# Moving the doubled rope tables into the opening block and retuning the emission delays of the small projections, indexer and pairs

A Trainium2 kernel in Tile, reviewed for correctness before it was run.

## The reference

~~~python
import jax, jax.numpy as jnp
from jax import lax
import numpy as np
D_MODEL = 1024
BATCH = 1
SEQ = 512
DEPTH = 2
HEAD_DIM = 64
BLOCK_Q = 128
ROPE_THETA = 10000.0
EPS = 1e-6
N_BRANCH = 3
FOX_HEADS = 8
FOX_WIDTH = FOX_HEADS * HEAD_DIM
DSA_HEADS = 8
DSA_WIDTH = DSA_HEADS * HEAD_DIM
DSA_KV_RANK = 128
IDX_HEADS = 8
IDX_DIM = 64
DSA_TOPK_MAX = 256
SB_HEADS = 8
SB_WIDTH = SB_HEADS * HEAD_DIM
IN_SIZES = (FOX_WIDTH, FOX_WIDTH, FOX_WIDTH, FOX_HEADS, FOX_WIDTH,
            DSA_WIDTH, DSA_KV_RANK, IDX_HEADS * IDX_DIM, IDX_DIM, IDX_HEADS, DSA_WIDTH,
            SB_WIDTH, SB_WIDTH, SB_WIDTH, SB_WIDTH,
            N_BRANCH * D_MODEL)
N_IN = sum(IN_SIZES)
kernel_name = "hybrid_fox_dsa_stickbreak_gated_block"
def rms_norm(x, g):
    x32 = x.astype(jnp.float32)
    y = x32 * lax.rsqrt(jnp.mean(x32 * x32, axis=-1, keepdims=True) + EPS)
    return (y * g.astype(jnp.float32)).astype(x.dtype)
def rope(x, positions):
    half = x.shape[-1] // 2
    inv_freq = ROPE_THETA ** (-jnp.arange(half, dtype=jnp.float32) / half)
    ang = positions.astype(jnp.float32)[..., None] * inv_freq
    if x.ndim == 4:
        ang = ang[:, :, None, :]
    cos, sin = jnp.cos(ang), jnp.sin(ang)
    x32 = x.astype(jnp.float32)
    x1, x2 = x32[..., :half], x32[..., half:]
    return jnp.concatenate([x1 * cos - x2 * sin, x2 * cos + x1 * sin], axis=-1).astype(x.dtype)
def fox_attention(q, k, v, log_f):
    S, d = q.shape[1], q.shape[3]
    scale = d ** -0.5
    F = jnp.cumsum(log_f, axis=1).transpose(0, 2, 1)
    outs = []
    for i in range(S // BLOCK_Q):
        q0, q1 = i * BLOCK_Q, (i + 1) * BLOCK_Q
        s = jnp.einsum('bqhd,bkhd->bhqk', q[:, q0:q1], k[:, :q1]).astype(jnp.float32) * scale
        bias = F[:, :, q0:q1, None] - F[:, :, None, :q1]
        mask = jnp.arange(q0, q1)[:, None] >= jnp.arange(q1)[None, :]
        p = jax.nn.softmax(jnp.where(mask, s + bias, -jnp.inf), axis=-1)
        outs.append(jnp.einsum('bhqk,bkhd->bqhd', p.astype(v.dtype), v[:, :q1]))
    return jnp.concatenate(outs, axis=1)
def dsa_attention(q, k, v, iq, ik, iw, k_top):
    S, d = q.shape[1], q.shape[3]
    scale = d ** -0.5
    idx_scale = IDX_DIM ** -0.5
    gather = jax.vmap(lambda a, i: a[i])
    outs = []
    for i in range(S // BLOCK_Q):
        q0, q1 = i * BLOCK_Q, (i + 1) * BLOCK_Q
        kend = max(q1, k_top)
        qpos = jnp.arange(q0, q1)
        si = jnp.einsum('bqhd,bkd->bqhk', iq[:, q0:q1], ik[:, :kend]).astype(jnp.float32) * idx_scale
        score = jnp.einsum('bqhk,bqh->bqk', jax.nn.relu(si), iw[:, q0:q1].astype(jnp.float32))
        score = jnp.where(jnp.arange(kend)[None, None, :] <= qpos[None, :, None], score, -jnp.inf)
        _, sel = lax.top_k(score, k_top)
        valid = sel <= qpos[None, :, None]
        k_sel = gather(k, sel)
        v_sel = gather(v, sel)
        s = jnp.einsum('bqhd,bqkd->bqhk', q[:, q0:q1], k_sel).astype(jnp.float32) * scale
        p = jax.nn.softmax(jnp.where(valid[:, :, None, :], s, -jnp.inf), axis=-1)
        outs.append(jnp.einsum('bqhk,bqkd->bqhd', p.astype(v.dtype), v_sel))
    return jnp.concatenate(outs, axis=1)
def stick_breaking_attention(q, k, v):
    S, d = q.shape[1], q.shape[3]
    scale = d ** -0.5
    outs = []
    for i in range(S // BLOCK_Q):
        q0, q1 = i * BLOCK_Q, (i + 1) * BLOCK_Q
        z = jnp.einsum('bqhd,bkhd->bhqk', q[:, q0:q1], k[:, :q1]).astype(jnp.float32) * scale
        mask = jnp.arange(q0, q1)[:, None] > jnp.arange(q1)[None, :]
        log_1m = jnp.where(mask, jax.nn.log_sigmoid(-z), 0.0)
        between = lax.cumsum(log_1m, axis=3, reverse=True) - log_1m
        a = jnp.where(mask, jnp.exp(jax.nn.log_sigmoid(z) + between), 0.0)
        outs.append(jnp.einsum('bhqk,bkhd->bqhd', a.astype(v.dtype), v[:, :q1]))
    return jnp.concatenate(outs, axis=1)
def mixer_layer(x, c, positions, w_ada, b_ada, g_norm, w_in, b_fgt, g_kv, w_kv_up,
                w_br_fox, w_br_dsa, w_br_sb, w_out):
    B, S, _ = x.shape
    k_top = min(DSA_TOPK_MAX, S // 4)
    mod = jax.nn.silu(c) @ w_ada + b_ada
    shift, scale, gate = jnp.split(mod, 3, axis=-1)
    h = rms_norm(x, g_norm) * (1.0 + scale[:, None, :]) + shift[:, None, :]
    z = h @ w_in
    points = [int(p) for p in np.cumsum(IN_SIZES)[:-1]]
    (fq, fk, fv, ff, fg,
     dq, dckv, diq, dik, diw, dg,
     sq, sk, sv, sg, merge) = jnp.split(z, points, axis=-1)
    heads = lambda t, n: t.reshape(B, S, n, HEAD_DIM)
    log_f = jax.nn.log_sigmoid((ff + b_fgt).astype(jnp.float32))
    y_fox = fox_attention(heads(fq, FOX_HEADS), heads(fk, FOX_HEADS), heads(fv, FOX_HEADS), log_f)
    y_fox = y_fox.reshape(B, S, FOX_WIDTH) * jax.nn.silu(fg)
    kv = rms_norm(dckv, g_kv) @ w_kv_up
    dk, dv = kv[..., :HEAD_DIM], kv[..., HEAD_DIM:]
    q_d = rope(heads(dq, DSA_HEADS), positions)
    dk = rope(dk, positions)
    iq = rope(diq.reshape(B, S, IDX_HEADS, IDX_DIM), positions)
    ik = rope(dik, positions)
    iw = diw * (IDX_HEADS ** -0.5)
    y_dsa = dsa_attention(q_d, dk, dv, iq, ik, iw, k_top)
    y_dsa = y_dsa.reshape(B, S, DSA_WIDTH) * jax.nn.silu(dg)
    y_sb = stick_breaking_attention(heads(sq, SB_HEADS), heads(sk, SB_HEADS), heads(sv, SB_HEADS))
    y_sb = y_sb.reshape(B, S, SB_WIDTH) * jax.nn.silu(sg)
    m_fox, m_dsa, m_sb = jnp.split(jax.nn.sigmoid(merge), N_BRANCH, axis=-1)
    mixed = m_fox * (y_fox @ w_br_fox) + m_dsa * (y_dsa @ w_br_dsa) + m_sb * (y_sb @ w_br_sb)
    return x + gate[:, None, :] * (mixed @ w_out)
def setup_inputs(seed: int = 0) -> dict:
    key = jax.random.key(seed)
    ks = jax.random.split(key, 16)
    nrm = lambda k, shape, s: jax.random.normal(k, shape, jnp.float32) * s
    D = D_MODEL
    x = nrm(ks[0], (BATCH, SEQ, D), 1.0)
    c = nrm(ks[1], (BATCH, D), 1.0)
    offsets = jax.random.randint(ks[2], (BATCH, 1), 0, SEQ, dtype=jnp.int32)
    positions = jnp.arange(SEQ, dtype=jnp.int32)[None, :] + offsets
    return {
        "x": x,
        "c": c,
        "positions": positions,
        "w_ada": nrm(ks[3], (DEPTH, D, 3 * D), 0.5 * D ** -0.5),
        "b_ada": nrm(ks[4], (DEPTH, 3 * D), 0.02),
        "g_norm": 1.0 + nrm(ks[5], (DEPTH, D), 0.02),
        "w_in": nrm(ks[6], (DEPTH, D, N_IN), D ** -0.5),
        "b_fgt": 2.0 + nrm(ks[7], (DEPTH, FOX_HEADS), 0.5),
        "g_kv": 1.0 + nrm(ks[8], (DEPTH, DSA_KV_RANK), 0.02),
        "w_kv_up": nrm(ks[9], (DEPTH, DSA_KV_RANK, 2 * HEAD_DIM), DSA_KV_RANK ** -0.5),
        "w_br_fox": nrm(ks[10], (DEPTH, FOX_WIDTH, D), FOX_WIDTH ** -0.5),
        "w_br_dsa": nrm(ks[11], (DEPTH, DSA_WIDTH, D), DSA_WIDTH ** -0.5),
        "w_br_sb": nrm(ks[12], (DEPTH, SB_WIDTH, D), SB_WIDTH ** -0.5),
        "w_out": nrm(ks[13], (DEPTH, D, D), D ** -0.5),
        "g_final": 1.0 + nrm(ks[14], (D,), 0.02),
    }
def reference(x, c, positions, w_ada, b_ada, g_norm, w_in, b_fgt, g_kv, w_kv_up,
              w_br_fox, w_br_dsa, w_br_sb, w_out, g_final):
    for l in range(DEPTH):
        x = mixer_layer(x, c, positions, w_ada[l], b_ada[l], g_norm[l], w_in[l], b_fgt[l],
                        g_kv[l], w_kv_up[l], w_br_fox[l], w_br_dsa[l], w_br_sb[l], w_out[l])
    return rms_norm(x, g_final)
_drawn_inputs = setup_inputs
def setup_inputs(seed=0):
    import zlib
    import numpy as np
    out = dict(_drawn_inputs(seed))
    spreads = {}
    factors = {'b_ada': 4.034, 'g_norm': 8.0, 'b_fgt': 2.985, 'g_kv': 8.0, 'g_final': 2.876}
    for name, (base, spread) in spreads.items():
        noise = np.random.default_rng([zlib.crc32(name.encode()), seed]).standard_normal(out[name].shape)
        drawn = base * np.exp(spread * noise) if base else spread * noise
        out[name] = __import__('jax').numpy.asarray(drawn.astype(out[name].dtype))
    for name, factor in factors.items():
        out[name] = (out[name] * factor).astype(out[name].dtype)
    return out
~~~

## The kernel before

This version passed the check below.

Parts that the change does not touch are left out, as marked.

~~~python
from contextlib import ExitStack
from collections import deque
from itertools import chain
import numpy as np
import concourse.bass as bass
import concourse.tile as tile
from concourse import mybir
from concourse.masks import make_identity
from concourse._compat import with_exitstack
F32 = mybir.dt.float32
F32R = mybir.dt.float32r
I32 = mybir.dt.int32
AF = mybir.ActivationFunctionType
ALU = mybir.AluOpType
P = 128
D = 1024
S = 512
KC = D // P
NB = S // P
NH = 8
HD = 64
DEPTH = 2
EPS = 1e-6
BIG = 1.0e30
SENT = -2.0e38
NEG = -3.0e38
O_FQ, O_FK, O_FV, O_FF, O_FG = 0, 512, 1024, 1536, 1544
O_DQ, O_DCKV, O_DIQ, O_DIK, O_DG = 2056, 2568, 2696, 3208, 3280
O_SQ, O_SK, O_SV, O_SG, O_MERGE = 3792, 4304, 4816, 5328, 5840
NSM = 208
class Trunk:
    def __init__(self, ctx, tc, args):
# ... lines 33 to 35 left out
        self.sb = ctx.enter_context(tc.tile_pool(name="sb", bufs=1))
        self.pp = ctx.enter_context(tc.tile_pool(name="pp", bufs=1, space=bass.MemoryType.PSUM))
        self.dr = ctx.enter_context(tc.tile_pool(name="dr", bufs=1, space=bass.MemoryType.DRAM))
# ... lines 39 to 43 left out
    def t(self, shape, dt, tag, bufs=1):
        self.n += 1
        return self.sb.tile(shape, dt, tag=tag, name=f"{tag}_{self.n}", bufs=bufs)
    def ps(self, tag, shape=(P, 512)):
        self.n += 1
        bufs = {"g": 3, "t": 4, "a": 1}[tag]
        return self.pp.tile(list(shape), F32, tag="p" + tag, name=f"p{tag}_{self.n}", bufs=bufs)
    def mm(self, o, s, m, first, last):
        self.now += int(np.prod(m.shape[1:])) / 2400.0
        self.nc.tensor.matmul(o, s, m, start=first, stop=last, skip_group_check=True)
    def tp(self, o, i, n=P):
        self.now += 0.109
        self.nc.tensor.transpose(o, i, self.ident[:n, :n])
    def mark(self, key, us=0.0):
        self.ready[key] = self.now + us
    def has(self, *key):
# ... lines 60 to 94 left out
    def lo(self, out, in_, hi, scale=None):
        if scale is None:
            self.nc.vector.tensor_tensor(out, in_, hi.bitcast(F32), ALU.subtract)
        else:
            self.nc.vector.scalar_tensor_tensor(out, in_, scale, hi.bitcast(F32), ALU.mult, ALU.subtract)
    def load(self, src, kc):
        raw = self.t([P, 1024], F32, "raw", 3)
        n = src.shape[1]
        v = raw[:, : kc * n].rearrange("p (k n) -> p k n", k=kc)
        self.nc.sync.dma_start(v, src.rearrange("(k p) n -> p k n", p=P))
        return v
    def split(self, v):
# ... lines 107 to 122 left out
    def gemm_b(self, ps, ws, n, tbs, ks=range(KC)):
        for i, tb in enumerate(tbs):
            sl = slice(tb * P, tb * P + P)
            o = ps[:, i * n:(i + 1) * n]
            for k in ks:
# ... lines 128 to 161 left out
    def forget_bias(self):
        self.bf = []
        for l in range(DEPTH):
            b = self.t([NH, 1], F32, f"bf{l}")
            self.nc.sync.dma_start(b, self.a["b_fgt"][l, :].unsqueeze(1))
            self.bf.append(b)
    def load_params(self):
        nc, a = self.nc, self.a
        row = lambda ap: ap.rearrange("(k p) -> k p", p=P)
        self.raw_c = self.t([8, P], F32, "tmp", 2)
        nc.scalar.dma_start(self.raw_c, row(a["c"][0]))
        self.raw_prm = self.t([72, P], F32, "tmp", 2)
        nc.scalar.dma_start(self.raw_prm[0:16, :], a["g_norm"].rearrange("l (k p) -> (l k) p", p=P))
        nc.scalar.dma_start(self.raw_prm[16:64, :], a["b_ada"].rearrange("l (k p) -> (l k) p", p=P))
        nc.scalar.dma_start(self.raw_prm[64:72, :], row(a["g_final"]))
    def condition(self):
        nc = self.nc
        self.prm_ps = self.ps("a")
        self.tp(self.prm_ps[:, :8], self.raw_c, 8)
        self.prm = self.t([P, 80], F32, "prm")
        nc.vector.tensor_copy(self.prm[:, 0:8], self.prm_ps[:, 0:8])
# ... lines 183 to 187 left out
    def params(self):
        self.tp(self.prm_ps[:, 8:80], self.raw_prm, 72)
        self.nc.vector.tensor_copy(self.prm[:, 8:80], self.prm_ps[:, 8:80])
    def load_positions(self):
        self.pi = self.t([P, NB, 2], I32, "pi")
        self.nc.sync.dma_start(self.pi, self.a["positions"][0].bitcast(I32).rearrange("(b p t) -> p b t", p=P, t=2))
    def rope_tables(self):
        nc = self.nc
        pf = self.t([P, NB], F32, "pf")
        nc.vector.tensor_copy(pf, self.pi[:, :, 0])
        half = HD // 2
        freq = np.float32(10000.0) ** (-(np.arange(half, dtype=np.float32) / np.float32(half)))
        fr = self.t([P, half], F32, "fr")
        for j in range(half):
            nc.gpsimd.memset(fr[:, j:j + 1], float(freq[j]))
        self.C = self.t([P, NB, HD], F32, "ropeC")
        self.Sg = self.t([P, NB, HD], F32, "ropeS")
        sh = [P, NB, half]
        ang = self.t([P, S], F32, "rq", 2)[:, :NB * half].rearrange("p (n f) -> p n f", n=NB)
        nc.vector.tensor_tensor(ang, pf.unsqueeze(2).to_broadcast(sh), fr.unsqueeze(1).to_broadcast(sh), ALU.mult)
        two_pi = 2.0 * np.pi
        c1 = 6.28125
# ... lines 210 to 212 left out
        pim = float(np.nextafter(np.float32(np.pi), np.float32(0)))
        for quarter, dst, neg in ((0.25, self.C, 0), (0.0, self.Sg, 1)):
            k = self.t(sh, F32, "rt1")
            r = self.t(sh, F32, "rt2")
# ... lines 217 to 222 left out
            nc.vector.tensor_scalar(r, r, -pim, None, ALU.max)
            nc.scalar.activation(dst[:, :, half:], r, AF.Sin)
            nc.vector.tensor_scalar(dst[:, :, :half], dst[:, :, half:], -1.0 if neg else 1.0, None, ALU.mult)
    def ada_sum(self, acc, v, j, k, k0=0):
        nc = self.nc
# ... lines 228 to 245 left out
    def ada(self, l, part, out, gap):
        out[part] = m = self.t([P, 8], F32, f"mod{part}", 2)
        for b in range(4):
            acc = self.t([P, 256], F32, "ada")
            for q in range(2):
                src = self.a["w_ada"][l, q * 512:(q + 1) * 512, part * D + b * 256:part * D + b * 256 + 256]
                v = self.load(src, 4)
                for j in range(4):
                    self.ada_sum(acc, v, j, 4 * q + j)
                yield gap
            yield from self.bank(1.0)
            self.ada_end(l, part, b, 256, acc, m, "t")
        self.mark(("ada", l, part), 2.0)
    def rstd(self, out, ssq, n):
        nc = self.nc
        nc.vector.tensor_scalar(out, ssq, 1.0 / n, EPS, ALU.mult, ALU.add)
        nc.gpsimd.tensor_tensor(out, out, self.mhalf[:, :out.shape[1]], ALU.pow)
    def load_x(self):
        xt = []
        for j in range(2):
            v = self.t([P, 2, D], F32, "vs", 2)
            self.nc.sync.dma_start(v, self.a["x"][0, j * 256:(j + 1) * 256, :].rearrange("(t p) d -> p t d", p=P))
            xt.append(v)
        return xt
    def spill(self, xc, k0):
# ... lines 271 to 273 left out
    def rows(self, r, tag, tbs):
        rb = self.ps(tag)
        for i, tb in enumerate(tbs):
            self.tp(rb[:, i * P:(i + 1) * P], r[:, tb:tb + 1].to_broadcast([P, P]))
        return rb
    def h(self):
# ... lines 280 to 295 left out
    def rope(self, outs, x, cb, sb):
        nc = self.nc
        _, n, _ = x.shape
        sw = lambda v: v.rearrange("p n (t f) -> p n t f", t=2)
        t1 = self.t([P, n, HD], F32, "rt1")
        t2 = self.t([P, n, HD], F32, "rt2")
        nc.vector.tensor_tensor(t1, x, cb, ALU.mult)
        nc.vector.tensor_tensor(sw(t2), sw(x)[:, :, ::-1, :], sw(sb), ALU.mult)
        for o in outs:
            nc.vector.tensor_tensor(o, t1, t2, ALU.add)
    def stack_q(self, qs, srcs, scale):
        half = (slice(0, 64), slice(64, 128))
        for i, (q, s) in enumerate(zip(qs, srcs)):
            a = half[i % 2]
            self.hi(q[a, :], s[a, :], scale)
        for i, (q, s) in enumerate(zip(qs, srcs)):
            a, b = half[i % 2], half[1 - i % 2]
            self.lo(q[b, :], s[a, :], q[a, :], scale)
    def stack_k(self, src, tags=(("kh", 5), ("kl", 5))):
        pt = self.ps("t")
        for tb in range(NB):
            self.tp(pt[:, tb * P:(tb + 1) * P], src[:, tb, :])
        kh, kl = [self.t([P, S], F32R, *x) for x in tags]
        self.hi(kh, pt)
        self.lo(kl, pt, kh)
        return kh, kl
    def small_raw(self, l, j):
        raw = self.t([P, 4, NSM], F32, "raw", 3)
        for dst, col, n in ((0, O_DCKV, 128), (128, O_DIK, 72), (200, O_FF, 8)):
            self.nc.sync.dma_start(raw[:, :, dst:dst + n],
                                   self.a["w_in"][l, j * 512:(j + 1) * 512, col:col + n].rearrange("(k p) n -> p k n", p=P))
        return raw
    def small_load(self, l, j):
        return self.split(self.small_raw(l, j))
    def small_take(self, sms, ps):
        sms.append(self.t([P, 2, NSM], F32, "tm", 2))
        self.nc.scalar.copy(sms[-1], ps[:, :2 * NSM].rearrange("p (t n) -> p t n", t=2))
    def small_post(self, l, sms):
# ... lines 334 to 340 left out
        gkv = self.t([P, 256], F32, "ada")[:, :P]
        nc.sync.dma_start(gkv, self.a["g_kv"][l:l + 1, :].to_broadcast([P, P]))
        sm = [sms[tb // 2][:, tb % 2, :] for tb in range(NB)]
        ssq = self.t([P, NB], F32, "ssq", 2)
        for tb in range(NB):
            junk = self.t([P, P], F32, "rt1")
            self.pin(nc.scalar.activation(junk, sm[tb][:, 0:P], AF.Square, accum_out=ssq[:, tb:tb + 1]))
        r = self.t([P, NB], F32, "rstd", 2)
        self.rstd(r, ssq, P)
        kn = self.t([P, NB, P], F32, "tmp", 2)
        for tb in range(NB):
            nc.vector.scalar_tensor_tensor(kn[:, tb, :], sm[tb][:, 0:P], r[:, tb:tb + 1], gkv, ALU.mult, ALU.mult)
        ik = self.t([P, NB, P], F32, "tmp", 2)
        for u in range(2):
            v = ik[:, 2 * u:2 * u + 2, :]
            self.rope([v[:, :, 0:64], v[:, :, 64:128]], sms[u][:, :, 128:192],
                      self.C[:, 2 * u:2 * u + 2, :], self.Sg[:, 2 * u:2 * u + 2, :])
        iw = self.t([P, NB, NH], F32, "iw")
        for u in range(2):
            nc.vector.tensor_scalar(iw[:, 2 * u:2 * u + 2, :], sms[u][:, :, 192:200], float(NH ** -0.5), float(HD ** -0.5),
                                    ALU.mult, ALU.mult)
        self.iw = iw
        yield 8.0
        pt = self.ps("t")
        for tb in range(NB):
            self.tp(pt[:, tb * P:(tb + 1) * P], kn[:, tb, :])
        nh = self.t([P, S], F32R, "y", 8)
        nl = self.t([P, S], F32R, "y", 8)
        self.hi(nh, pt)
        self.lo(nl, pt, nh)
        pt = self.ps("t")
        for tb in range(NB):
            self.tp(pt[:NH, tb * P:(tb + 1) * P], sm[tb][:, 200:208])
        z = self.t([NH, S], F32, "fm", 2)
        w = self.t([NH, S], F32, "fm", 2)
        self.pin(nc.scalar.activation(z, pt[:NH, :], AF.Identity, bias=self.bf[l]))
        nc.scalar.activation(w, z, AF.Abs)
        nc.scalar.activation(w, w, AF.Sigmoid)
        nc.scalar.activation(w, w, AF.Ln)
        nc.vector.scalar_tensor_tensor(z, z, 0.0, w, ALU.min, ALU.add)
        nc.vector.tensor_tensor_scan(w, z, z, 0.0, ALU.add, ALU.bypass)
        self.frow = []
        for j in range(2):
            fr = self.t([P, S], F32, "mix", 8)
            nc.scalar.dma_start(fr[0:P:32, :], w[4 * j:4 * j + 4, :])
            self.frow.append(fr)
        yield 3.0
        self.ik = self.stack_k(ik, (("y", 8), ("y", 8)))
        self.mark(("ik", l), 3.0)
        ps = self.ps("a")
        for tb in range(NB):
            s = slice(tb * P, tb * P + P)
            for i, (x, y) in enumerate(((nh, wh), (nh, wl), (nl, wh))):
                self.mm(ps[:, s], x[:, s], y, i == 0, i == 2)
        kv = ps.rearrange("p (t c) -> p t c", t=NB)
        dv = self.t([P, NB, 192], F32R, "dvs")
        self.hi(dv[:, :, 0:64], kv[:, :, 64:128])
        self.hi(dv[:, :, 128:192], kv[:, :, 64:128])
        self.lo(dv[:, :, 64:128], kv[:, :, 64:128], dv[:, :, 0:64])
        self.dv = dv
        dk = self.t([P, NB, P], F32, "tmp", 2)
        self.rope([dk[:, :, 0:64], dk[:, :, 64:128]], kv[:, :, 0:64], self.C, self.Sg)
        yield 5.0
        yield from self.bank(3.0)
        self.dk = self.stack_k(dk)
    def turn_tables(self):
        self.CT, self.ST = [self.t([P, S], F32, n) for n in ("ropeCT", "ropeST")]
        for src, dst in ((self.C, self.CT), (self.Sg, self.ST)):
            pt = self.ps("t")
            both = self.t([P, NB, 2, HD], F32, "tmp", 2)
            self.nc.vector.tensor_copy(both, src.unsqueeze(2).to_broadcast([P, NB, 2, HD]))
            for tb in range(NB):
                self.tp(pt[:, tb * P:(tb + 1) * P], both[:, tb, :, :].rearrange("p a d -> p (a d)"))
            self.nc.vector.tensor_copy(dst, pt)
    def rope_pair(self, ps, ts, scale, qs):
        nc = self.nc
        n = ts.stop - ts.start
        ps = ps[:, ts]
        t1 = self.t([P, S], F32, "rq", 2)[:, :n]
        t2 = self.t([P, S], F32, "rq", 2)[:, :n]
        for j in range(4):
            nc.scalar.copy(t2[32 * j:32 * j + 32, :], ps[32 * (j ^ 1):32 * (j ^ 1) + 32, :])
        nc.vector.tensor_tensor(t1, ps, self.CT[:, ts], ALU.mult)
        nc.vector.tensor_tensor(t2, t2, self.ST[:, ts], ALU.mult)
        nc.vector.tensor_tensor(t1, t1, t2, ALU.add)
        q = [self.t([P, S], F32R, "qst", 6)[:, :n] for _ in range(2)]
        self.stack_q(q, (t1, t1), scale)
        qs += q
    def rope_q(self, l, col, ts, scale, qs, key, tag="g"):
        for j in range(2):
            w = self.a_unit(l, col + j * P)
            ps = self.ps("g" if j else tag)
            yield from self.gemm_a(ps, w, self.h(), range(KC), ts)
            self.rope_pair(ps, ts, scale, qs)
        self.mark(key, 8.0)
    def indexer(self, l, iqs):
        nc = self.nc
        self.score = [None] + [self.t([P, (b + 1) * P], F32, f"score{b}") for b in range(1, NB)]
        yield self.has("ik", l)
        kh, kl = self.ik
        for h in range(NH):
            if h % 4 == 0:
                yield self.has("iq", l, h // 4)
            q = iqs[h // 4][h % 4]
            for b in range(1, NB):
                n = (b + 1) * P
                yield from self.bank(T_HOLD)
                ps = self.ps("t")
                st = q[:, (b - 1) * P:b * P]
                self.mm(ps[:, :n], st, kh[:, :n], True, False)
                self.mm(ps[:, :n], st, kl[:, :n], False, True)
                r = self.t([P, 512], F32, "tmp", 2)
                nc.scalar.activation(r[:, :n], ps[:, :n], AF.Relu)
                s = self.score[b]
                w = self.iw[:, b, h:h + 1]
                if h == 0:
                    nc.vector.tensor_scalar(s, r[:, :n], w, None, ALU.mult)
                else:
                    nc.vector.scalar_tensor_tensor(s, r[:, :n], w, s, ALU.mult, ALU.add)
                yield IDX_GAP
            self.mark(("ix", l, h))
        for b in range(1, NB):
            d = self.score[b][:, b * P:(b + 1) * P]
# ... lines 464 to 506 left out
    def sb_block(self, b, q, kh, kl):
# ... lines 508 to 522 left out
        return s
    def head(self, l, kind, h, prev, y, block, vst, done):
        pr = []
        for b in range(NB):
            if b == 1 and prev:
                yield self.has("t", *prev)
            yield from self.bank(T_HOLD)
            pr.append(block(b))
            yield QK_GAP
        self.mark(("qk", l, kind, h))
        yield SM_GAP if kind == "sb" else SM_GAP + 1.2
        yield lambda: not self.av_busy
        self.av_busy = True
        av = self.ps("a")
        th, tl = {}, {}
        for kb in range(NB + 1):
            if kb < NB:
# ... lines 540 to 542 left out
                for qb in range(kb, NB):
                    self.tp(pt[:, (qb - kb) * P:(qb - kb + 1) * P], pr[qb][:, kb * P:(kb + 1) * P])
                th[kb] = self.t([P, 512], F32R, "pt", 4)
                tl[kb] = self.t([P, 512], F32R, "pt", 4)
                self.hi(th[kb][:, :n], pt[:, :n])
                self.lo(tl[kb][:, :n], pt[:, :n], th[kb][:, :n])
                if kb == 1:
                    self.mark(("t", l, kind, h))
            if kb:
                k = kb - 1
# ... lines 553 to 561 left out
    def gate_tile(self, ps):
        nc = self.nc
        th = self.t([P, S], F32, "tmp", 2)
        nc.scalar.activation(th, ps, AF.Tanh, scale=0.5)
        g = self.t([P, S], F32, "gt", 2)
        nc.vector.scalar_tensor_tensor(g, th, 1.0, ps, ALU.add, ALU.mult)
        return g
    def take_av(self, y, o, av):
# ... lines 570 to 573 left out
        nc.vector.tensor_tensor(y[a, :], y[a, :], av[a, :], ALU.add)
    def finish_pair(self, l, kind, p, gs, y, ys, wait):
        nc = self.nc
        yield lambda: p in gs
        g = gs[p]
        nc.vector.tensor_tensor(y, y, g, ALU.mult)
        if wait:
            yield wait
        yh = self.t([P, S], F32R, "y", 8)
        yl = self.t([P, S], F32R, "y", 8)
        self.hi(yh, y)
        self.lo(yl, y, yh)
        ys[p] = (yh, yl)
        self.mark((kind, l, "y", p), 4.0)
    def values(self, l, col, u, out, key):
        nc = self.nc
        out[u] = vs = self.t([P, NB, 4 * P], F32R, "vs", 2)
        def post(i, ps):
            pv = ps.rearrange("p (a b d) -> p a b d", a=4, b=2)
            dst = vs[:, 2 * i:2 * i + 2, :].rearrange("p t (a b d) -> p (t a) b d", a=2, b=4)
            self.hi(dst[:, :, 0::3, :], pv)
            self.lo(dst[:, :, 1:3, :], pv, dst[:, :, 0::3, :])
            if i:
                self.mark(key, 3.0)
        yield from self.b_gemm(l, col + u * 256, range(NB), post)
    def pair_q(self, ps, scale, q):
        q += [self.t([P, S], F32R, "qst", 6) for _ in range(2)]
        self.stack_q(q, (ps, ps), scale)
    def pair_k(self, ps, k):
        half = (slice(0, 64), slice(64, 128))
        for o in range(2):
            kh = self.t([P, S], F32R, "kh", 5)
            kl = self.t([P, S], F32R, "kl", 5)
            self.nc.gpsimd.memset(kl[half[1 - o], :].bitcast(F32), 0.0)
            k.append((kh, kl))
        for (kh, _), a in zip(k, half):
            self.hi(kh[a, :], ps[a, :])
        for (kh, kl), a in zip(k, half):
            self.lo(kl[a, :], ps[a, :], kh[a, :])
        for (kh, _), a, b in zip(k, half, half[::-1]):
            self.hi(kh[b, :], kh[a, :].bitcast(F32))
    def pair(self, l, kind, cols, p, scale, st):
        q, k = st[p] = ([], [])
        yield from self.a_gemm(l, cols[0] + p * P, lambda ps: self.pair_q(ps, scale, q))
        yield from self.a_gemm(l, cols[1] + p * P, lambda ps: self.pair_k(ps, k))
        self.mark((kind, l, "pair", p), 3.0)
    def silu(self, l, col, p, gs):
        def post(ps):
            gs[p] = self.gate_tile(ps)
        yield from self.a_gemm(l, col + p * P, post)
    def gate(self, l, b, m, th):
        yield from self.a_gemm(l, O_MERGE + b * D + m * P,
                               lambda ps: self.nc.scalar.activation(th, ps, AF.Tanh, scale=0.5))
    def merge(self, l, b, m, wname, ys, th, wb):
        nc = self.nc
        if m % 2 == 0:
            wb[:] = self.split(self.load(self.a[wname][l, :, m * P:m * P + 256], 4))
        py = self.ps("g")
        wh, wl = wb
        c = slice((m % 2) * P, (m % 2) * P + P)
        for k in range(4):
            self.mm3(py, wh[:, k, c], wl[:, k, c], ys[k][0], ys[k][1], k == 0, k == 3)
            yield
        nc.vector.scalar_tensor_tensor(th, th, 1.0, py, ALU.add, ALU.mult)
        if b:
            nc.vector.tensor_tensor(self.mix[m], self.mix[m], th, ALU.add)
    def project(self, l, gate, out, st):
        nc = self.nc
        last = l + 1 == DEPTH
        mH, mL = [], []
        for m in range(KC):
            mH.append(self.t([P, S], F32R, *(("kh", 5) if m < 5 else ("kl", 5))))
            mL.append(self.t([P, S], F32R, *(("qst", 6) if m < 6 else ("pt", 4))))
            self.hi(mH[m], self.mix[m])
            self.lo(mL[m], self.mix[m], mH[m])
        xc = st["xc"] = []
        acc = self.t([P, S], F32, "fm", 2)
        r = st["r"] = self.t([P, NB], F32, "rstd", 2)
        rows = [self.t([P, 2, D], F32, "vs", 2) for _ in range(2)] if last else None
        wu, pss, xrs = {}, {}, {}
        nh = 4
        def rest(m, ts):
            ps, xn = pss[m][:, ts], xc[m][:, ts]
            nc.vector.scalar_tensor_tensor(xn, ps, gate[:, m:m + 1], xrs[m][:, ts], ALU.mult, ALU.add)
            if m == 0:
                nc.scalar.activation(acc[:, ts], xn, AF.Square)
            else:
                sq = self.t([P, S], F32, "tm", 2)
                nc.scalar.activation(sq[:, ts], xn, AF.Square)
                nc.vector.tensor_tensor(acc[:, ts], acc[:, ts], sq[:, ts], ALU.add)
            if last:
                nc.scalar.activation(xn, xn, AF.Copy, scale=self.prm[:, 72 + m:73 + m])
                yield 2.0
                pt = self.ps("t")
                for tb in range(ts.start // P, ts.stop // P):
                    self.tp(pt[:, tb * P:(tb + 1) * P], xc[m][:, tb * P:(tb + 1) * P])
                for u in range(ts.start // 256, ts.stop // 256):
                    nc.scalar.copy(rows[u][:, :, m * P:(m + 1) * P],
# ... lines 672 to 674 left out
            if m == KC - 1:
# ... lines 676 to 682 left out
                if last:
                    for i in range(2):
                        o = rows[u][:, i, :]
                        tb = 2 * u + i
                        nc.vector.tensor_scalar(o, o, r[:, tb:tb + 1], None, ALU.mult)
                        nc.sync.dma_start(out[0, tb * P:(tb + 1) * P, :], o)
                else:
                    yield 2.5
# ... lines 691 to 694 left out
                    self.make_h(xc, rb, mod[1], mod[0], range(KC), slice(u * 256, u * 256 + 256))
                self.mark(("h", l + 1, u), 0.0)
        for half in (None, 0, 1):
            for m in (range(KC - nh) if half is None else range(KC - nh, KC)):
                ts = slice(0, S) if half is None else slice(half * 256, half * 256 + 256)
                if not half:
                    wu[m] = self.split(self.load(self.a["w_out"][l, :, m * P:(m + 1) * P], KC))
                    xrs[m] = self.t([P, S], F32, "yf", 4)
                    nc.scalar.dma_start(xrs[m], self.xd[m])
                    xc.append(self.t([P, S], F32, "mix", 8))
                    pss[m] = self.ps("t" if m > 4 and m % 2 else "g")
                yield from self.gemm_a(pss[m], wu[m], (mH, mL), range(KC), ts)
                self.spawn(rest(m, ts))
    def first_layer(self, fox, posts, mod):
# ... lines 709 to 711 left out
        singles = (fox[0], fox[1], fox[2], gates + 256)
        homes = (("qst", 6), ("kh", 5), ("kl", 5), ("yf", 4))
        wt = [[self.t([P, 1024], F32R, tag, 4).rearrange("p (k n) -> p k n", k=KC) for tag in ("wh", "wl")]
              for _ in singles]
# ... lines 716 to 719 left out
        def load_gates(b):
            v = raws["g", b] = self.t([P, 2, 256], F32, *(("yf", 4) if b % 2 else ("kh", 5)))
            nc.sync.dma_start(v, w_in[b * 256:(b + 1) * 256, gates:gates + 256].rearrange("(k p) n -> p k n", p=P))
        def load_ada(b):
            ada[b] = []
            for k in range(KC):
                home = ("y", 8) if b % 2 == 0 else ("tmp", 2) if k < 2 else ("gt", 2) if k < 4 else ("pt", 4)
                ada[b].append(self.t([P, 2, 256], F32, *home))
                src = w_ada[k * P:(k + 1) * P, 0:2 * D].rearrange("p (t n) -> p t n", t=2)[:, :, b * 256:b * 256 + 256]
                nc.sync.dma_start(ada[b][k], src)
        load_single(0, 0)
        load_ada(0)
# ... lines 732 to 742 left out
        def turn(k, tbs):
            for tb in tbs:
                self.tp(pts[k][:, tb * P:(tb + 1) * P], xt[tb // 2][:, tb % 2, k * P:(k + 1) * P])
        def take(k):
            (nc.vector.tensor_copy if k in (0, 1, 3, 5) else nc.scalar.copy)(xc[k], pts[k])
        for tb in range(NB):
            junk = self.t([P, D], F32, "wh", 4)
            nc.scalar.activation(junk, xt[tb // 2][:, tb % 2, :], AF.Square, accum_out=ssq[:, tb:tb + 1])
        for k in range(7):
            turn(k, (0, 1))
# ... lines 753 to 758 left out
        take(2)
        pts.append(self.ps("t"))
        turn(7, range(NB))
        for k in range(3, KC):
            take(k)
        rb = self.ps("t")
        for tb in range(NB):
            self.tp(rb[:, tb * P:(tb + 1) * P], r[:, tb:tb + 1].to_broadcast([P, P]))
        self.new_h()
        h = self.h()
# ... lines 769 to 819 left out
                    w = [x[:, k - 2 * b, (u - 4) * P:(u - 3) * P] for x in gw[b]]
                self.mm3(ps, *w, h[0][k], h[1][k], k == 0, k == KC - 1)
        norm(0)
        ada_sums(0, lambda: (norm(1), split_single(0, 0)))
        chunks(0)
        split_single(1, 0)
        split_gates(0)
        split_single(2, 0)
        split_single(3, 0)
        norm(2)
        norm(3)
        for b in range(4):
            if b < 2:
                load_ada(b + 2)
                if b == 0:
                    for i in range(4):
                        load_single(i, 1)
                load_gates(b + 2)
            if b == 1:
                self.load_positions()
                self.forget_bias()
                for k in range(3):
                    nc.sync.dma_start(self.xd[k], xc[k])
            for u in (0, 1, 4, 5):
                unit(u, b)
            if b < 3:
                ada_sums(b + 1)
                chunks(b + 1)
                split_gates(b + 1)
                if b == 0:
                    for i in range(4):
                        split_single(i, 2)
                if b < 2:
                    norm(2 * b + 4)
                    norm(2 * b + 5)
            else:
                ws = [self.split(v) for v in small]
                self.mix[:3] = [self.t([P, S], F32, "mix", 8) for _ in range(3)]
                for m, u in enumerate((4, 5)):
                    nc.scalar.activation(self.mix[m], pss[u], AF.Tanh, scale=0.5)
            if b == 1:
                small = [self.small_raw(0, j) for j in range(2)]
            for u in (2, 3):
                unit(u, b)
        self.rope_tables()
        posts[0](pss[0])
        posts[1](pss[1])
        nc.scalar.activation(self.mix[2], pss[3], AF.Tanh, scale=0.5)
        posts[2](pss[2])
        return xc, ws
    def opening(self, l, fox, st, gs, xc, mod):
        q, k = st[0] = ([], [])
        sms = []
        def take_gate(ps):
            gs[0] = self.gate_tile(ps)
        post = (lambda ps: self.pair_q(ps, -0.125, q), lambda ps: self.pair_k(ps, k), take_gate)
        if l == 0:
            with self.tc.manual_schedule(engines={mybir.EngineType.DVE, mybir.EngineType.Activation, mybir.EngineType.Pool}):
                xc, ws = self.first_layer(fox, post, mod)
        h = self.h()
        sps = [self.ps("t") for _ in range(2)]
        if l == 0:
            for u in range(2):
                for kc in range(KC):
                    yield from self.gemm_b(sps[u], ws, NSM, (2 * u, 2 * u + 1), (kc,))
                self.small_take(sms, sps[u])
            self.spawn(self.small_post(l, sms), 2.0)
            self.spawn(self.spill(xc[3:], 3), 1.0)
            self.turn_tables()
            self.mark(("fox", l, "pair", 0), 0.0)
            return
        else:
            ws = [self.small_load(l, j) for j in range(2)]
            wu = [self.a_unit(l, c) for c in fox[:2]]
            pss = [self.ps("g") for _ in range(2)]
            for u in range(2):
                if u:
                    yield self.has("h", l, 1)
                ts = slice(u * 256, u * 256 + 256)
                for kc in range(KC):
                    yield from self.gemm_b(sps[u], ws, NSM, (2 * u, 2 * u + 1), (kc,))
                    for i in range(2):
                        yield from self.gemm_a(pss[i], wu[i], h, (kc,), ts)
                self.small_take(sms, sps[u])
                if u:
                    self.spawn(self.small_post(l, sms), 2.0)
                    for i in range(2):
                        post[i](pss[i])
            wu.append(self.a_unit(l, fox[2]))
            pss.append(self.ps("g"))
            yield from self.gemm_a(pss[2], wu[2], h)
        post[2](pss[2])
        self.mark(("fox", l, "pair", 0), 3.0)
    def attention(self, l, L):
        self.av_busy = False
        prev = None
        self.spawn(self.indexer(l, L["iq"]))
        for kind, scale, period in (("fox", -0.125, FOX_T), ("sb", 0.125, SB_T), ("dsa", -0.125, DSA_T)):
            st, gs, ys = L[kind]
            den = y = None
            for h in range(NH):
                p, o = h // 2, h % 2
                if kind == "dsa":
                    yield self.has("dq", l, h // 4)
                    q = L["dq"][h // 4][h % 4]
                    vst = lambda kb, o=o: self.dv[:, kb, 64 * o:64 * o + P]
                else:
                    yield self.has(kind, l, "pair", p)
                    yield self.has("v" + kind, l, h // 4)
                    q, k = st[p][0][o], st[p][1]
                    vst = lambda kb, h=h, vs=L["v" + kind]: vs[h // 4][:, kb, (h % 4) * P:(h % 4 + 1) * P]
                if o == 0:
                    y = self.t([P, S], F32, "yf", 4)
                    den = None if kind == "sb" else self.t([P, 2, NB], F32, "den", 2)
                if kind == "fox":
                    block = lambda b, h=h, q=q, k=k[o], d=den[:, o, :]: self.fox_block(h, b, q, *k, d)
                elif kind == "sb":
                    block = lambda b, q=q, k=k[o]: self.sb_block(b, q, *k)
                else:
                    block = lambda b, q=q, d=den[:, o, :]: self.dsa_block(b, q, d)
                wait = {"fox": None, "sb": self.has("merged", l, 0), "dsa": self.has("merged", l, 2)}[kind]
                done = lambda kind=kind, p=p, gs=gs, y=y, ys=ys, wait=wait: self.finish_pair(
                    l, kind, p, gs, y, ys, wait)
                self.spawn(self.head(l, kind, h, prev, y, block, vst, done))
                prev = (l, kind, h)
                yield period
    def later(self, l, mod, nxt):
# ... lines 947 to 949 left out
    def layer(self, l, xc, mod, nxt, out, carry):
        fox, sb = (O_FQ, O_FK, O_FG), (O_SQ, O_SK, O_SG)
        L = {k: ({}, {}, {}) for k in ("fox", "sb", "dsa")}
        L.update(iq=[[], []], dq=[[], []], vfox={}, vsb={})
        F, B, A = L["fox"], L["sb"], L["dsa"]
# ... lines 955 to 959 left out
        dq = lambda u: self.rope_q(l, O_DQ + u * 256, slice(0, S), -0.125, L["dq"][u], ("dq", l, u))
        val = lambda kind, col, u: self.values(l, col, u, L["v" + kind], ("v" + kind, l, u))
        pair = lambda kind, cols, p, scale: self.pair(l, kind, cols, p, scale, L[kind][0])
        silu = lambda kind, col, p: self.silu(l, col, p, L[kind][1])
        def gate0(m):
            if self.mix[m]:
# ... lines 966 to 974 left out
        for p in (1, 2, 3):
            yield from pair("fox", fox, p, -0.125)
            yield from silu("fox", O_FG, p)
            yield from gate0(2 * p - 1)
            if p < 3:
                yield from gate0(2 * p)
        yield from val("sb", O_SV, 0)
        yield from pair("sb", sb, 0, 0.125)
        yield from silu("sb", O_SG, 0)
        yield from pair("sb", sb, 1, 0.125)
        yield from silu("sb", O_SG, 1)
        yield from val("sb", O_SV, 1)
# ... lines 987 to 990 left out
        for m in range(KC):
            if m == 2:
                yield from pair("sb", sb, 2, 0.125)
                yield from silu("sb", O_SG, 2)
            if m == 6:
                yield from pair("sb", sb, 3, 0.125)
                yield from silu("sb", O_SG, 3)
            yield from self.merge(l, 0, m, "w_br_fox", F[2], self.mix[m], wb)
        self.mark(("merged", l, 0))
        yield self.has("qk", l, "sb", 5)
        yield from dq(0)
# ... lines 1002 to 1016 left out
        for m in range(KC):
# ... lines 1018 to 1028 left out
            yield from self.merge(l, 2, m, "w_br_sb", B[2], ths[m], wb)
        self.mark(("merged", l, 2))
        for m in range(G1, KC):
            yield from gate1(m)
# ... lines 1033 to 1051 left out
    def run(self, out):
        self.xd = self.dr.tile([KC, P, S], F32, name="xd")
# ... lines 1054 to 1058 left out
IDX_GAP, TOPK_GAP = 1.3, 4.0
QK_GAP, SM_GAP, AV_GAP, T_HOLD = 1.6, 2.0, 3.2, 4.0
# ... lines 1061 to 1064 left out
_INS = ["x", "c", "positions", "w_ada", "b_ada", "g_norm", "w_in", "b_fgt", "g_kv", "w_kv_up",
        "w_br_fox", "w_br_dsa", "w_br_sb", "w_out", "g_final"]
_OUTS = [((1, S, D), "float32")]
def kernel(**inputs):
# ... lines 1069 to 1075 left out
    for name in _INS:
        a = _np.ascontiguousarray(inputs[name])
        if a.dtype.kind in "iu":
            a = a.astype(_np.int64)
        arrays[f"in_{name}_dram"] = a
        args[name] = nc.dram_tensor(f"in_{name}_dram", a.shape, _mybir.dt.from_np(a.dtype), kind="ExternalInput").ap()
    outs = []
    for i, (shape, dtype) in enumerate(_OUTS):
        dt = _mybir.dt.from_np(_np.dtype(dtype))
        outs.append(nc.dram_tensor(f"out_{i}_dram", shape, dt, kind="ExternalOutput").ap())
# ... lines 1086 to 1091 left out
~~~

## The change

The duplicated cos and sin tables that feed the transposed rope tables are now built on VectorE inside the manually scheduled first layer, right after `rope_tables()`, in two idle "yf" slots instead of the two contended "tmp" slots. `turn_tables` then only transposes and copies out, and it runs before `small_post` and `spill` are spawned. Three pacing values grow: the "ik" mark to 8.0, the pair mark to 5.0, and the wait before `stack_k(dk)` to 25.0. TensorE then meets those transposes and score matmuls when their operands are likely to be ready.

~~~diff
--- before.py
+++ after.py
@@ -385,9 +385,9 @@
             nc.scalar.dma_start(fr[0:P:32, :], w[4 * j:4 * j + 4, :])
             self.frow.append(fr)
         yield 3.0
         self.ik = self.stack_k(ik, (("y", 8), ("y", 8)))
-        self.mark(("ik", l), 3.0)
+        self.mark(("ik", l), 8.0)
         ps = self.ps("a")
         for tb in range(NB):
             s = slice(tb * P, tb * P + P)
             for i, (x, y) in enumerate(((nh, wh), (nh, wl), (nl, wh))):
@@ -399,19 +399,17 @@
         self.lo(dv[:, :, 64:128], kv[:, :, 64:128], dv[:, :, 0:64])
         self.dv = dv
         dk = self.t([P, NB, P], F32, "tmp", 2)
         self.rope([dk[:, :, 0:64], dk[:, :, 64:128]], kv[:, :, 0:64], self.C, self.Sg)
-        yield 5.0
+        yield 25.0
         yield from self.bank(3.0)
         self.dk = self.stack_k(dk)
     def turn_tables(self):
         self.CT, self.ST = [self.t([P, S], F32, n) for n in ("ropeCT", "ropeST")]
-        for src, dst in ((self.C, self.CT), (self.Sg, self.ST)):
+        for src, dst in zip(self.both, (self.CT, self.ST)):
             pt = self.ps("t")
-            both = self.t([P, NB, 2, HD], F32, "tmp", 2)
-            self.nc.vector.tensor_copy(both, src.unsqueeze(2).to_broadcast([P, NB, 2, HD]))
             for tb in range(NB):
-                self.tp(pt[:, tb * P:(tb + 1) * P], both[:, tb, :, :].rearrange("p a d -> p (a d)"))
+                self.tp(pt[:, tb * P:(tb + 1) * P], src[:, tb, :, :].rearrange("p a d -> p (a d)"))
             self.nc.vector.tensor_copy(dst, pt)
     def rope_pair(self, ps, ts, scale, qs):
         nc = self.nc
         n = ts.stop - ts.start
@@ -615,9 +613,9 @@
     def pair(self, l, kind, cols, p, scale, st):
         q, k = st[p] = ([], [])
         yield from self.a_gemm(l, cols[0] + p * P, lambda ps: self.pair_q(ps, scale, q))
         yield from self.a_gemm(l, cols[1] + p * P, lambda ps: self.pair_k(ps, k))
-        self.mark((kind, l, "pair", p), 3.0)
+        self.mark((kind, l, "pair", p), 5.0)
     def silu(self, l, col, p, gs):
         def post(ps):
             gs[p] = self.gate_tile(ps)
         yield from self.a_gemm(l, col + p * P, post)
@@ -861,8 +859,12 @@
                 small = [self.small_raw(0, j) for j in range(2)]
             for u in (2, 3):
                 unit(u, b)
         self.rope_tables()
+        self.both = []
+        for src in (self.C, self.Sg):
+            self.both.append(self.t([P, NB, 2, HD], F32, "yf", 4))
+            nc.vector.tensor_copy(self.both[-1], src.unsqueeze(2).to_broadcast([P, NB, 2, HD]))
         posts[0](pss[0])
         posts[1](pss[1])
         nc.scalar.activation(self.mix[2], pss[3], AF.Tanh, scale=0.5)
         posts[2](pss[2])
@@ -882,11 +884,11 @@
             for u in range(2):
                 for kc in range(KC):
                     yield from self.gemm_b(sps[u], ws, NSM, (2 * u, 2 * u + 1), (kc,))
                 self.small_take(sms, sps[u])
+            self.turn_tables()
             self.spawn(self.small_post(l, sms), 2.0)
             self.spawn(self.spill(xc[3:], 3), 1.0)
-            self.turn_tables()
             self.mark(("fox", l, "pair", 0), 0.0)
             return
         else:
             ws = [self.small_load(l, j) for j in range(2)]
~~~

## The check

The check is the build for the chip, then a run in the instruction-level simulator with its race detector on. The run must end, and the outputs must be finite and agree with the reference within bounds. The ways it can end:

A. it passes
B. a data race: two accesses to the same memory (SBUF, PSUM or DRAM) that nothing orders, a PSUM bank conflict among them
C. a semaphore race: a wait that different increments can meet, or an increment or clear that is not ordered with a wait and can change what the wait sees
D. deadlock or hang: instructions wait on each other for ever, whether the build finds the cycle, the simulator stops, or the run times out
E. NaN or inf turns up in an output or on the way
F. wrong values: finite, but they differ from the reference by more than the check allows
G. a read of memory that was never written or still holds another tile's data, or an access out of bounds
H. the build refuses the kernel: no space, an operand or instruction that the hardware rules do not allow, or a check of the builder such as low-precision accumulation
I. the chip stops the program with an error

## The review, before the run

The arithmetic is unchanged. What can break is slot order and emission order.

**"yf" slots (4).**
- The visible users before the new tiles are `load_single(3, 0)`, `load_single(3, 1)`, `load_gates(1)` and `load_gates(3)`, which makes four. Each is read only by a split.
- The last splits, `split_gates(b + 1)` at b=2 and `split_single(i, 2)` at b=0, precede `self.rope_tables()` in the manual order of VectorE, ScalarE and Pool. The two `both` writes therefore wait only on earlier instructions.
- The tiles are freed by eight transposes in `turn_tables`. Attention asks for its first `y` in "yf" only after `has("fox", 0, "pair", 0)`, which is marked after `turn_tables`. Two slots are free even before that.
- Size: [P, 4, 2, 64] is 512 floats, the same as [P, 512] and [P, 2, 256], so the tag does not grow.

**Contents and lifetime of `self.both`.** The copy has the same source, broadcast and shape as before, and every element is written. C and Sg are complete, because the loop follows `rope_tables()` on the same engine. `turn_tables` is called only for l == 0, after `first_layer` sets the list.

**PSUM.**
- `turn_tables` takes two "t" banks after `sps[0]` and `sps[1]`, as before. Both were already given to `small_take`, and the spawned generators presumably start later.
- Four 128-column transposes fill 512 fp32, one bank by the Trainium skill's "PSUM — Partial Sum Buffer" page.
- The "a" bank used for `kv` is read by `hi`, `lo` and `rope` before `yield 25.0`, so the longer wait does not hold it against `av`.

**"tmp" slots (2).**
- This is the doubtful place. `dk` now holds one slot for at least 25 model microseconds, so about 20 more than before.
- The visible users in that window are the indexer's `r` and `gate_tile`'s `th`. Each needs one slot and frees it after one VectorE operation, so one slot suffices.
- The transposes of `dk` need only `dk` and a "t" bank, and indexer banks are freed as each `r` is written. No cycle appears.
- `kn` and `ik` already held both slots for a stretch in the passing version. The old `both` tiles have left this tag.

**"kh"/"kl" slots (5).**
- `stack_k(dk)` may now be emitted after fox pair 1, or even after pair 2. In the worst order (pairs 0, 1, 2, then `dk`), six tiles precede it, and both pair 2 and `dk` wait for the heads of pair 0.
- Besides other tiles, those heads need pair 0's operands and "t" banks. A waiting `dk` bank leaves three of four, so they likely progress.
- `project` needs five "kh" and three "kl". By then the dsa heads have read `self.dk`.

**Is `self.dk` set in time?** No mark guards it, but dsa follows eight fox heads and eight stick-breaking heads. A delay of 20 cannot reach that far, so layer 1 does not pick up layer 0's tile.

**"qst" slots (6) and the later indexer.** The "ik" mark moves the indexer by 5, about one gemm: 24 matmuls of 512 columns at 2400 per microsecond is 5.1. A cycle would close if a gemm blocked on the three "g" banks were emitted ahead of the score matmuls of heads 0 to 3. By the pairs loop that takes several more gemms (pair 1, its silu, in layer 1 two gates, pair 2). The hidden lines 955–974 set the exact order, so this is not fully closed.

**"y" slots (8).** `nh`, `nl`, two for `ik` and eight for fox make pair 3 wait for the indexer. No operand of the indexer is a fox output, so the longer mark likely only delays it.

**Races and numerics.** Tile derives the semaphores from the tiles. No manual wait or increment is added, and no dtype or scale changes.

The least trust belongs to `yield 25.0`, because it holds a "tmp" slot while hidden blocks may use the same tag.

A 86%, B 1%, C 1%, D 7%, E 1%, F 2%, G 1%, H 1%, I 0%.

Forecast: A.

## The result

The version passed the check. It also gave the right result on a Trainium2 chip.

## An earlier try

An earlier version of this change deadlocked:

~~~text
DeadlockException: Deadlock detected!
Tile tmp_185_922 (needed by I-923, InstTensorCopy from kernel.py::410) is waiting for a slot of tag 'tmp' of pool 'sb' (bufs=2); all of that tag's slots are held by tmp_169_857, tmp_170_862.
Tile wh_261_1318 (needed by I-1320, InstActivation from kernel.py::94) is waiting for a slot of tag 'wh' of pool 'sb' (bufs=4); all of that tag's slots are held by wh_192_961, wh_195_967, wh_219_1148, wh_237_1222.
Tile raw_328_1636 (needed by I-1637, InstDMACopy from kernel.py::104) is waiting for a slot of tag 'raw' of pool 'sb' (bufs=3); all of that tag's slots are held by raw_260_1316, raw_263_1322, raw_308_1556.
If the tiles on a line above must be live at the same time, raise bufs= for their tag or give some of them another tag.
  line 1087, in kernel: with _tile.TileContext(nc, schedule_with_timeline_sim=True) as tc:
~~~

From that version to this one:

~~~diff
--- before.py
+++ after.py
@@ -380,44 +380,41 @@
         nc.vector.scalar_tensor_tensor(z, z, 0.0, w, ALU.min, ALU.add)
         nc.vector.tensor_tensor_scan(w, z, z, 0.0, ALU.add, ALU.bypass)
         self.frow = []
         for j in range(2):
             fr = self.t([P, S], F32, "mix", 8)
             nc.scalar.dma_start(fr[0:P:32, :], w[4 * j:4 * j + 4, :])
             self.frow.append(fr)
         yield 3.0
         self.ik = self.stack_k(ik, (("y", 8), ("y", 8)))
-        self.mark(("ik", l), 5.0)
+        self.mark(("ik", l), 8.0)
         ps = self.ps("a")
         for tb in range(NB):
             s = slice(tb * P, tb * P + P)
             for i, (x, y) in enumerate(((nh, wh), (nh, wl), (nl, wh))):
                 self.mm(ps[:, s], x[:, s], y, i == 0, i == 2)
         kv = ps.rearrange("p (t c) -> p t c", t=NB)
         dv = self.t([P, NB, 192], F32R, "dvs")
         self.hi(dv[:, :, 0:64], kv[:, :, 64:128])
         self.hi(dv[:, :, 128:192], kv[:, :, 64:128])
         self.lo(dv[:, :, 64:128], kv[:, :, 64:128], dv[:, :, 0:64])
         self.dv = dv
         dk = self.t([P, NB, P], F32, "tmp", 2)
         self.rope([dk[:, :, 0:64], dk[:, :, 64:128]], kv[:, :, 0:64], self.C, self.Sg)
-        yield 12.0
+        yield 25.0
         yield from self.bank(3.0)
         self.dk = self.stack_k(dk)
     def turn_tables(self):
         self.CT, self.ST = [self.t([P, S], F32, n) for n in ("ropeCT", "ropeST")]
-        for src, dst in ((self.C, self.CT), (self.Sg, self.ST)):
-            both = self.t([P, NB, 2, HD], F32, "tmp", 2)
-            self.nc.vector.tensor_copy(both, src.unsqueeze(2).to_broadcast([P, NB, 2, HD]))
-            yield 4.0
+        for src, dst in zip(self.both, (self.CT, self.ST)):
             pt = self.ps("t")
             for tb in range(NB):
-                self.tp(pt[:, tb * P:(tb + 1) * P], both[:, tb, :, :].rearrange("p a d -> p (a d)"))
+                self.tp(pt[:, tb * P:(tb + 1) * P], src[:, tb, :, :].rearrange("p a d -> p (a d)"))
             self.nc.vector.tensor_copy(dst, pt)
     def rope_pair(self, ps, ts, scale, qs):
         nc = self.nc
         n = ts.stop - ts.start
         ps = ps[:, ts]
         t1 = self.t([P, S], F32, "rq", 2)[:, :n]
         t2 = self.t([P, S], F32, "rq", 2)[:, :n]
         for j in range(4):
             nc.scalar.copy(t2[32 * j:32 * j + 32, :], ps[32 * (j ^ 1):32 * (j ^ 1) + 32, :])
@@ -857,18 +854,22 @@
                 ws = [self.split(v) for v in small]
                 self.mix[:3] = [self.t([P, S], F32, "mix", 8) for _ in range(3)]
                 for m, u in enumerate((4, 5)):
                     nc.scalar.activation(self.mix[m], pss[u], AF.Tanh, scale=0.5)
             if b == 1:
                 small = [self.small_raw(0, j) for j in range(2)]
             for u in (2, 3):
                 unit(u, b)
         self.rope_tables()
+        self.both = []
+        for src in (self.C, self.Sg):
+            self.both.append(self.t([P, NB, 2, HD], F32, "yf", 4))
+            nc.vector.tensor_copy(self.both[-1], src.unsqueeze(2).to_broadcast([P, NB, 2, HD]))
         posts[0](pss[0])
         posts[1](pss[1])
         nc.scalar.activation(self.mix[2], pss[3], AF.Tanh, scale=0.5)
         posts[2](pss[2])
         return xc, ws
     def opening(self, l, fox, st, gs, xc, mod):
         q, k = st[0] = ([], [])
         sms = []
         def take_gate(ps):
@@ -878,21 +879,21 @@
             with self.tc.manual_schedule(engines={mybir.EngineType.DVE, mybir.EngineType.Activation, mybir.EngineType.Pool}):
                 xc, ws = self.first_layer(fox, post, mod)
         h = self.h()
         sps = [self.ps("t") for _ in range(2)]
         if l == 0:
             for u in range(2):
                 for kc in range(KC):
                     yield from self.gemm_b(sps[u], ws, NSM, (2 * u, 2 * u + 1), (kc,))
                 self.small_take(sms, sps[u])
+            self.turn_tables()
             self.spawn(self.small_post(l, sms), 2.0)
             self.spawn(self.spill(xc[3:], 3), 1.0)
-            self.spawn(self.turn_tables())
             self.mark(("fox", l, "pair", 0), 0.0)
             return
         else:
             ws = [self.small_load(l, j) for j in range(2)]
             wu = [self.a_unit(l, c) for c in fox[:2]]
             pss = [self.ps("g") for _ in range(2)]
             for u in range(2):
                 if u:
                     yield self.has("h", l, 1)
~~~

## Which parts matter

Each of these was run through the same check:

- the change without its part at lines 389 to 389 (from `self.mark(("ik", l), 3.0)`) of the kernel before: passed the check
- the change without its part at lines 403 to 403 (from `yield 5.0`) of the kernel before: passed the check
- the change without its part at lines 408 to 413 (from `for src, dst in ((self.C, self.CT), (self.Sg, self.ST)):`) of the kernel before: passed the check

## Why

The arithmetic is the same as before. What the change moves is the order in which slots are asked for, so that is where it could have failed.

**"tmp" (two slots): where the earlier try died.**
- Counting from the earlier try's hunk start at 380, kernel.py::410 is `self.nc.vector.tensor_copy(both, ...)`. The waiter `tmp_185_922` is therefore a doubled table.
- The holders have adjacent names, 169 and 170, and ids 857 and 862. In `small_post`, `kn` is made, four `scalar_tensor_tensor` fill it, one per `tb`, and `ik` is made next with no yield between. One tile plus four instructions takes 857 to 862, so the holders are most likely `kn` and `ik`.
- In code order the holders (857, 862) come before the waiter (922).
- `kn` is freed by its transposes, which stand behind `yield 8.0` and write a "t" bank. `ik` is freed later still, in `stack_k(ik, ...)`.
- The earlier `turn_tables` was a generator, started by `self.spawn(self.turn_tables())`. It asked for `both`, ran `yield 4.0`, and then took its own "t" bank.

If that bank was asked for before `kn`'s bank, the cycle closes. Tiles of one tag are first written in code order, so `kn`'s bank waits for the table's bank. That bank waits for `both`, and `both` waits for `kn` or `ik`. The message does not print this link, nor which of the two `both` copies was stuck. The "wh" and "raw" waiters have higher ids, and the message does not say how they tie in.

**Why this version escapes.** `turn_tables` has no yield and is called directly, before `self.spawn(self.small_post(l, sms), 2.0)`. Its copies, banks and transposes are issued as one piece, so `small_post` cannot come between them. The doubled tables also use "yf" rather than "tmp".

**What the partial runs decide.** The version that keeps the old body of the loop, with `both` in "tmp", also passed. There the call is still direct and the body has no yield. So moving the tiles to "yf" is not needed for the pass; it is a second margin. The kernel before also called the function directly, after the spawns, and passed. The spawn and the yield inside the function are in none of the versions that passed; the failing try's delays differ as well, as the next paragraph says.

**The delays.** With the "ik" mark back at 3.0 the kernel passed, and with the wait back at `yield 5.0` it passed. Neither number is needed. The earlier try's 5.0 and 12.0 lie between values that passed, though not in the same combination. Holding `dk` longer leaves one "tmp" slot. The visible users, `r` and `th`, each need one at a time, and the run shows that the left-out users fit as well.

**"yf" (four slots).** The `both` copies follow `self.rope_tables()` inside the manually scheduled region. The visible earlier users of the tag are read by splits before that point. The eight transposes in `turn_tables` free both tiles before `self.mark(("fox", l, "pair", 0), 0.0)` lets attention ask for `y`.

**Contents.** `nc.vector.tensor_copy(self.both[-1], ...)` fills every element from C and Sg. Their upper halves are written by the Sin activation on ScalarE and their lower halves by VectorE, so the order on one engine is not the whole reason they are finished: Tile orders both writes before the copy. Reading `self.both` before `first_layer` had run would fail, but the only call shown is in the `l == 0` branch.

**Not settled.** The pair mark of 5.0 was not taken out alone. No run put only the spawn, or only the yield, back into this version. Whether longer delays would fail is not run.

## On a chip

This version also gave the right result on a Trainium2 chip, so the simulator's pass was borne out by that run. What stays open is speed: the yields are model times, while the Trainium skill's "TensorE: Matmul & The Clock Gate" page says the TensorE clock halves when idle, so the retuned delays need a measurement on the chip.

## The review in hindsight

The forecast of A was right. The step nearest to the earlier try's deadlock was to follow the "tmp" slots: "`kn` and `ik` already held both slots for a stretch in the passing version. The old `both` tiles have left this tag." The earlier try deadlocked on that tag, with holders that fit those two tiles.

The review stopped short of the stronger reason. The run with the old loop body passed with the tables in "tmp"; there `turn_tables` is called directly and has no yield between the copy and its "t" bank. The review's guess that "the spawned generators presumably start later" is not needed for these tiles in this version, because `turn_tables` is issued in full before the two spawn calls.

It gave the least trust to `yield 25.0`. Runs with 5.0 and with 25.0 both passed, so no printed run puts a fault there.

## What to carry to other kernels

When a helper asks for a slot of a small tag and then a PSUM bank, check whether another generator can hold that tag's slots across a yield and ask for the bank that frees them only after the helper has asked for its own. The spawned helper with a yield deadlocked here, while the same work called in one piece passed, even in the same two-slot tag. On a deadlock message, match the holders to code by counting tile names and ids, then look for what must be issued before each holder is freed.
